# A change to a kernel

A Trainium2 kernel in raw Bass. Each change is traced through the code before it is run; then its result is given, and at the end why.

## The inputs

From the reference program:

~~~python
D_MODEL = 1024
BATCH = 1
SEQ = 256
DEPTH = 1
SSD_D_INNER = 1024
SSD_HEAD_DIM = 64
SSD_HEADS = SSD_D_INNER // SSD_HEAD_DIM
SSD_GROUPS = 2
SSD_STATE = 128
SSD_CONV = 4
SSD_CHUNK = 128
SSD_CONV_DIM = SSD_D_INNER + 2 * SSD_GROUPS * SSD_STATE
ATTN_HEAD_DIM = 128
ATTN_HEADS_PER_GROUP = 4
DILATED_GROUPS = ((128, 1), (512, 4), (2048, 16))
ATTN_HEADS = ATTN_HEADS_PER_GROUP * len(DILATED_GROUPS)
ATTN_WIDTH = ATTN_HEADS * ATTN_HEAD_DIM
ATTN_OUT_WIDTH = ATTN_HEADS_PER_GROUP * ATTN_HEAD_DIM
POOL_WINDOWS = (2, 4, 8, 16)
POOL_WIDTH = 1024
POOL_GROUP_WIDTH = POOL_WIDTH // len(POOL_WINDOWS)
N_BRANCHES = 3
D_FF = 4 * D_MODEL
EPS = 1e-6
IN_SIZES = (SSD_D_INNER, SSD_CONV_DIM, SSD_HEADS, ATTN_WIDTH, ATTN_WIDTH, ATTN_WIDTH, POOL_WIDTH, N_BRANCHES * D_MODEL)
IN_WIDTH = SSD_D_INNER + SSD_CONV_DIM + SSD_HEADS + 3 * ATTN_WIDTH + POOL_WIDTH + N_BRANCHES * D_MODEL
DEPTH_2 = 2
HEAD_DIM = 64
A_Q_HEADS = 8
A_KV_HEADS = 2
WINDOW = 128
N_BUCKETS = 32
def setup_inputs(seed=0):
    out = dict(first_inputs(seed))
    for name, value in second_inputs(seed + 1).items():
        if name != "x":
            out[name + "_2"] = value
    return out
def setup_inputs(seed=0):
    import zlib
    import numpy as np
    out = dict(_drawn_inputs(seed))
    spreads = {}
    factors = {'conv_b': 8.0,
     'd_skip': 6.009,
     'ssd_norm_w': 3.493,
     'q_norm_w': 7.292,
     'k_norm_w': 6.938,
     'pool_scale': 3.257,
     'rel_bias_2': 3.86,
     'norm_mix_w_2': 5.2,
     'norm_ffn_w_2': 6.277,
     'final_norm_w_2': 25.036,
     'attn_sinks_2': 48.611,
     'dn_norm_w_2': 8.0,
     'lru_conv_b_2': 39.894,
     'lru_gate_a_b_2': 200.0,
     'lru_gate_x_b_2': 64.0,
     'moe_router_b_2': 28.536}
    for name, (base, spread) in spreads.items():
        noise = np.random.default_rng([zlib.crc32(name.encode()), seed]).standard_normal(out[name].shape)
        drawn = base * np.exp(spread * noise) if base else spread * noise
        out[name] = jnp.asarray(drawn.astype(out[name].dtype))
    for name, factor in factors.items():
        out[name] = (out[name] * factor).astype(out[name].dtype)
    return out
~~~

## The kernel

This version passes the check below. Parts that the changes do not touch are left out, as marked.

~~~python
import math
from contextlib import ExitStack
import numpy as np
import concourse.bass as bass
from concourse import mybir
P = 128
F32 = mybir.dt.float32
F32R = mybir.dt.float32r
ACT = mybir.ActivationFunctionType
ALU = mybir.AluOpType
AX = mybir.AxisListType
D = 1024
S = 256
KT = D // P
TT = S // P
# ... lines 16 to 23 left out
EXPERTS = 8
# ... lines 25 to 35 left out
def constant_columns():
# ... lines 37 to 39 left out
    parts = {
# ... lines 41 to 102 left out
RING = 3
# ... lines 104 to 106 left out
LATER_STAGES = ("ff1", "ff2", "ffn", "ffn_down", "cd_xy", "cd_y", "cd_sc", "cd_out")
SPLIT_STAGES = ("q", "k", "v", "gate_attn", "attn_out", "u", "gp_a", "gp_b", "pool_out", "dt", "xbc", "z", "gate_ssd", "ssd_out",
                "mix_out") + LATER_STAGES
SPLIT_UNITS = (0, 1, 3, 4)
class Plan:
# ... lines 112 to 115 left out
        self.parts = []
        self.parts_of = []
    def add(self, name, chunks):
        self.stage[name] = (len(self.chunks), self.steps)
        for pieces, kt, n, steps in chunks:
            self.steps += steps
            per = PART // n
            first = len(self.parts)
            if name in SPLIT_STAGES:
                self.parts += [(len(self.chunks), k, min(k + per, kt)) for k in range(0, kt, per)]
            self.parts_of.append(range(first, len(self.parts)))
            self.chunks.append((pieces, kt, n, self.steps))
    def released(self, q):
        chunk = self.parts[q][0]
# ... lines 130 to 176 left out
    both = []
# ... lines 178 to 202 left out
        self.eng, self.step, self.count, self.last = eng, step, {}, None
    def __call__(self, ins, sem=None):
        sem = sem or self.step
        ins.then_inc(sem, 1)
        self.count[sem.name] = self.count.get(sem.name, 0) + 1
        self.last = (sem, self.count[sem.name])
    def settle(self):
        self.eng.wait_ge(*self.last)
# ... lines 211 to 217 left out
FH, FT, FP = 2048, 13312, 15360
XN, EG, EH, ES, ESEL, EY, MO, FROW, ECHOICE = 10240, 12288, 13312, 14336, 15360, 16128, 17152, 18176, 10240
DOUT, DQKV, DKB, DGS, WRAW = 0, 2048, 5120, 6144, 7168
WS, WPT, T5_OFF, WQ, WK, WV = 10276, 12324, 14372, 16420, 17444, 17956
# ... lines 222 to 230 left out
LH = LOUT
ARENA = 19456
XN_OF = (13312, 0, 0, 14372, 0, XN)
H_OF = {0: 16384, 1: 2048, 3: 10240, 4: 2048}
# ... lines 235 to 243 left out
SUMS_AT = {2: 5, 4: 1}
def build(nc, w, consts_dram, const_at, out, scratch):
    with ExitStack() as ctx:
        def sb(name, *shape):
            return ctx.enter_context(nc.sbuf_tensor(name, [P, *shape], F32))
        sems = {}
        def sem(name):
            if name not in sems:
                sems[name] = ctx.enter_context(nc.semaphore(name))
            return sems[name]
# ... lines 254 to 257 left out
        gain = sb("gain", D)
# ... lines 259 to 262 left out
        router = sb("router", KT, EXPERTS)
# ... lines 264 to 266 left out
        h_low = ctx.enter_context(nc.sbuf_tensor("h_low", [P, KT, S], F32R))
        with ExitStack() as early:
            part_high = early.enter_context(nc.sbuf_tensor("part_high", [P, HIGHS, PART], F32R))
            slab, ada, arena_t, ring, hT = (
                early.enter_context(nc.sbuf_tensor(name, [P, *shape], F32))
# ... lines 272 to 274 left out
        with ExitStack() as rounded:
            _, arena_split, ring_low, h_high = (
                rounded.enter_context(nc.sbuf_tensor(name, [P, *shape], F32R))
# ... lines 278 to 283 left out
        def split_sb(name, *shape):
            return ctx.enter_context(nc.sbuf_tensor(name, [P, *shape], F32R))
# ... lines 286 to 291 left out
        ps = ctx.enter_context(nc.psum_tensor("ps", [P, 8, 512], F32))
        A = alloc_views(arena_t)
        slab_a = A(SLAB_AT, 3, 2 * D)
        slab_b = slab[:].rearrange("p a n -> p (a n)").rearrange("p (a n) -> p a n", n=D)
        TABLES = {"pool": ("pool_first0", "dist00", POOL_AT), "dist": ("dist00", "bucket_line", DIST_AT)}
# ... lines 297 to 299 left out
        def table(name):
            first, _, at = TABLES[name[:4]]
            o, n = const_at[name]
            return arena_t[:, at + o - const_at[first][0]:at + o - const_at[first][0] + n]
        def split_views(q):
            chunk, k0, k1 = plan.parts[q]
# ... lines 306 to 314 left out
        ident, ones = con("ident"), con("ones")
# ... lines 316 to 337 left out
        lin_done = sem("lin_done")
# ... lines 339 to 343 left out
        def lin0(name):
            return plan.stage[name][1]
# ... lines 346 to 365 left out
        def _(sp):
# ... lines 367 to 379 left out
            for i, (pieces, kt, n, _) in enumerate(plan.chunks):
# ... lines 381 to 390 left out
                for name, stage in (("dist", "k"), ("pool", "pool_mix")):
                    if i == plan.stage[stage][0]:
                        first, end, at = TABLES[name]
# ... lines 394 to 450 left out
        def _(pool):
            first = ada_w[0].rearrange("(p k) n -> p k n", p=P)
# ... lines 453 to 470 left out
            for k in range(KT):
                if k >= 3:
                    pool.wait_ge(sem("slab_used"), 2 * KT + k - 2)
# ... lines 474 to 479 stand in the diff
                pool.dma_start(ada[0:1, :], src.rearrange("(a n) -> a n", a=1)).then_inc(sem("ada_bias"), 16)
                for j in range(2 * KT):
# ... lines 482 to 525 left out
        def _(pe):
            def weights(name, c):
                i = plan.stage[name][0] + c
# ... lines 529 to 538 stand in the diff
                n = wt.shape[2]
                for t in range(TT):
                    if g >= 4:
                        pe.wait_ge(evacuated, g - 3)
                    for k in range(KT):
                        mm = pe.matmul(ps[:, g % 4, 0:n], lhs[:, k, t * P:(t + 1) * P], wt[:, k, :],
# ... lines 545 to 556 left out
            def feature_chunk(name, c, bank, first_of=None):
                for q, k0, k1, w_, last in parts_of(name, c):
                    tiles = w_[0].shape[2] // P
                    for x_, y_ in TERMS:
                        if y_:
                            pe.wait_ge(sem("low_part"), q + 1)
                        if first_of is not None and (x_, y_) != (0, 1):
                            done = 4 * SPLIT_UNITS.index(first_of) + (k1 + 1) // 2
                            pe.wait_ge(sem("h_low" if x_ else "h_high"), done)
                        for j in range(tiles):
                            for k in range(k0, k1):
                                end = last and (y_, k) == (1, k1 - 1) and (j % 2 == 1 or j == tiles - 1)
                                mm = pe.matmul(ps[:, bank + j // 2, (j % 2) * S:(j % 2 + 1) * S],
                                               w_[y_][:, k - k0, j * P:(j + 1) * P], h_split[x_][:, k, :],
                                               start=(x_ + y_ + k + j % 2 == 0), stop=end)
                                if end:
                                    mm.then_inc(lin_done, 1)
                    if not last:
                        mm.then_inc(sem("part_done"), 1)
            def token_part(name, c, i, outs, terms=TERMS):
                chunk = plan.stage[name][0] + c
# ... lines 578 to 581 left out
                last = q == plan.parts_of[chunk][-1]
# ... lines 583 to 598 left out
            def down_parts(name, n_chunks, lhs, ready, unit, k_of=lambda k: k):
# ... lines 600 to 606 left out
                for c in range(n_chunks):
                    kept = []
                    size = plan.chunks[plan.stage[name][0] + c][1]
                    if unit and c == SUMS_AT.get(unit, n_chunks - 1):
                        pe.wait_ge(*{1: (sem("y_low"), 8), 2: (sem("ff_relu"), 16), 4: (sem("sw_product"), 11),
                                     5: (sem("cd_out1"), 14)}[unit])
                        turn_modulation(unit)
                    for q, k0, _, w_, last in parts_of(name, c):
                        pe.wait_ge(sem("low_part"), q + 1)
                        ready(k_of(n))
                        if c < n_chunks - 1 or k0 < size - 2:
# ... lines 618 to 624 left out
                            if unit and SUMS_AT.get(unit) == c and q == plan.parts_of[plan.stage[name][0] + c][0]:
                                pe.wait_ge(sem("mod_taken"), unit + 2)
                                modulation_gain()
# ... lines 628 to 630 left out
                for t in range(TT):
                    for h in range(2):
                        for j, (w_, k) in enumerate(kept):
                            mm = terms(w_, k, t, h, False, j == 1)
                            if (t, h, j) == (1, 1, 0):
                                mm.then_inc(sem("part_done"), 1)
# ... lines 637 to 648 stand in the diff
            def turn_modulation(u):
                pe.wait_ge(sem("ada_ready"), u + 3)
                for j in range(2 * KT):
                    mm = pe.transpose(ps[:, j // 4, (j % 4) * P:(j % 4 + 1) * P], ada[:, j * P:(j + 1) * P], ident)
# ... lines 653 to 664 left out
                mm.then_inc(sem("mod_summed"), 1)
            def modulation_gain(bank=2):
                for h in range(2):
# ... lines 668 to 683 stand in the diff
                pe.matmul(ps[:, 6 + h % 2, 0:383], A(LINE_LHS, 8, P)[0:33, h, :], A(BUCKET_AT, 383)[0:33, :],
                          start=True, stop=True).then_inc(sem("line_mm"), 1)
            pe.wait_ge(sem("operand_ready"), OPERAND_READY["line_lhs"])
# ... lines 687 to 689 left out
            for i, n in enumerate(row_n):
                mm = pe.transpose(ps[:, 2, i * P:i * P + n], A(ROWS_AT, 3, P)[0:n, i, :], ident[0:n, 0:n])
            mm.then_inc(sem("line_mm"), 1)
            turn_normed(0)
# ... lines 694 to 698 left out
            pe.wait_ge(sem("mod_taken"), 2)
# ... lines 700 to 787 left out
            for c in range(KT):
                g, bank, o = c // 2, 4 + c // 2, (c % 2) * S
# ... lines 790 to 799 left out
            wt = weights("pool_mix", 0)
# ... lines 801 to 820 left out
            pe.matmul(ps[:, 5, 32:48], con("after"), dtA[:, 0, :], start=True, stop=True).then_inc(sem("product_done"), 1)
# ... lines 822 to 911 left out
            for t in range(TT):
                pe.wait_ge(sem("operand_ready"), OPERAND_READY[f"mix_done{t}"])
                for k in range(KT):
                    mm = pe.transpose(ps[:, 2 * t + k // 4, (k % 4) * P:(k % 4 + 1) * P],
                                      A(0, TT, D)[:, t, k * P:(k + 1) * P], ident)
                mm.then_inc(sem("product_done"), 1)
            mixT = halves(MIXT, KT)
            down_parts("mix_out", 2, lambda x_, k: mixT[x_][:, k, :],
                       lambda k: pe.wait_ge(sem("y_low"), 7 + k // 4), 1)
            turn_normed(1)
            for c in range(8):
                if c >= 2:
                    pe.wait_ge(sem("ff_relu"), 2 * c - 2)
                if c == 1:
                    pe.wait_ge(sem("gain_out"), 1)
# ... lines 927 to 936 stand in the diff
                mm = pe.matmul(ps[:, 2, 0:S], wt[:, k, 0:P], hT[:, k, :], start=(k == 0), stop=(k == KT - 1))
            mm.then_inc(lin_done, 1)
            for t in range(TT):
                for k in range(KT):
                    mm = pe.matmul(ps[:, 3, t * P:(t + 1) * P], hT[:, k, t * P:(t + 1) * P], wt[:, k, P:2 * P],
                                   start=(k == 0), stop=(k == KT - 1))
                mm.then_inc(lin_done, 1)
            wt = ring[:, plan.stage["kva"][0] % RING, 2 * D:2 * D + 128].rearrange("p (k n) -> p k n", n=16)
# ... lines 945 to 951 left out
            def window_scores(i):
                t, par = i // 2, i % 2
                n, lo = (t + 1) * P, 64 * par
                if t == 0:
                    pe.wait_ge(sem("ab_out1"), 4)
# ... lines 957 to 963 left out
            def window_turn(i):
# ... lines 965 to 970 left out
                for b in range(4 * (t + 1)):
                    bank = 4 + par if t == 0 else 4 + b // 4
# ... lines 973 to 987 left out
            for g in range(6):
                if g % 2 == 0:
                    wt = weights("qkv_b", g // 2)
                pe.wait_ge(sem("ab_out1"), g + 1 if g < 2 else g + 3)
# ... lines 992 to 1041 left out
            def pair_products(t):
                tok = slice(t * P, (t + 1) * P)
                for a in range(4):
                    for par in range(2):
                        lo, bank = 64 * par, 4 - 4 * par
# ... lines 1047 to 1052 left out
            def turn_inverse(l, b):
# ... lines 1054 to 1056 left out
                for a in range(4):
                    sl = slice(a * P, (a + 1) * P)
# ... lines 1059 to 1067 left out
            pe.wait_ge(sem("ab_out1"), 10)
# ... lines 1069 to 1079 left out
            wt = weights("gate_b", 0)
# ... lines 1081 to 1085 left out
            for l in range(1, len(LEVELS)):
                for b in range(4):
                    pe.wait_ge(sem("dn_T"), 4 * (l - 1) + b + 1)
                    for a in range(4):
                        sl = slice(a * P, (a + 1) * P)
                        mm = pe.matmul(ps[:, U_BANK[b], sl], LQ[b][:, a, 1, :], T[:, b, sl], start=True, stop=True)
                    mm.then_inc(sem("dn_u"), 1)
                for b in range(4):
# ... lines 1094 to 1100 left out
                    for a in range(4):
                        sl = slice(a * P, (a + 1) * P)
# ... lines 1103 to 1182 left out
            for t in range(TT):
                if t == 1:
                    window_out(slice(10, 16)).then_inc(lin_done, 1)
# ... lines 1186 to 1190 left out
            wt = weights("ab_out", 1)
            for t in range(TT):
                pe.wait_ge(sem("ob_out"), t + 1)
                for h in range(2):
                    for k in range(4):
                        mm = pe.matmul(ps[:, 4 + 2 * t + h, :], abT[:, 4 + k, t * P:(t + 1) * P],
                                       wt[:, k, h * 512:(h + 1) * 512], start=False, stop=(k == 3))
                    if t + h < 2:
                        mm.then_inc(sem("down_out"), 1)
            mm.then_inc(lin_done, 1)
            turn_normed(3)
            for c in range(6):
                for kind in range(2):
                    if c >= 1:
                        pe.wait_ge(sem("sw_silu") if kind == 0 else sem("sw_product"), 2 * c)
                    if (c, kind) == (0, 1):
                        pe.wait_ge(sem("gain_out"), 3)
                    feature_chunk("ffn", 2 * c + kind, 2 * kind, first_of=None if c + kind else 3)
            sw_hidden = halves(FH, 22)
            down_parts("ffn_down", 6, lambda x_, k: sw_hidden[x_][:, k, :], lambda k: pe.wait_ge(sem("pair_split"), PAIRS0["sw"] + k // 2 + 1), 4)
            turn_normed(4)
            xcc = A(LX, KT, S)
            def lru_product(name, g0):
                wt = weights(name, 0)
                for g in range(g0, g0 + 4):
                    if g >= 4:
                        pe.wait_ge(sem("lru_gate"), 2 * (g - 3))
                    for i in range(2):
                        n = 2 * (g % 4) + i
                        mm = pe.matmul(ps[:, 4 + g % 4, i * S:(i + 1) * S], wt[:, n, :], xcc[:, n, :],
                                       start=True, stop=True)
                    mm.then_inc(lin_done, 1)
            for c in range(7):
# ... lines 1224 to 1228 left out
                if c == 4:
                    lru_product("lru_x", 4)
                if c == 1:
                    pe.wait_ge(sem("gain_out"), 4)
                name, first = (("cd_xy", 0), ("cd_y", 3), ("cd_sc", 4))[(c >= 3) + (c >= 4)]
# ... lines 1234 to 1245 stand in the diff
            mask = A(MO, TT, EXPERTS)
            pe.matmul(ps[:, 1, 0:8], con("until"), mask[:, 0, :], start=True, stop=True)
# ... lines 1248 to 1322 left out
        def _(act):
            L = Lane(act, sem("act_step"))
            eps = con("eps")
            def f(o, i, fn, s=None, **kw):
                L(nc.scalar.activation(o, i, fn, **kw), s)
            def copy(o, i, s=None):
                L(nc.scalar.copy(o, i), s)
# ... lines 1330 to 1337 left out
            def half_squares(u, t, h):
                sl = slice(h * 512, (h + 1) * 512)
# ... lines 1340 to 1347 left out
            def turned_odd(u, t, tiles=range(1, KT, 2)):
                dst = A(H_OF[u], KT, S) if u in H_OF else hT
                act.wait_ge(sem("h_turned"), TT * u + t + 1)
                for k in tiles:
                    f(dst[:, k, t * P:(t + 1) * P], ps[:, 4 * t + k % 2, (k // 2) * P:(k // 2 + 1) * P], ACT.Identity,
                      sem("h_odd") if u or k >= 4 else None, scale=shift[:, u % 2, k:k + 1],
                      bias=shift[:, u % 2, KT + k:KT + k + 1])
            def h_high(u, r):
                two = slice(2 * r, 2 * r + 2)
# ... lines 1357 to 1376 stand in the diff
                copy(gain[:], ps[:, 2:4, :].rearrange("p a n -> p (a n)"), sem("gain_out"))
            def feed(i, a=0, b=4):
                for q in plan.parts_of[i][a:b]:
                    if q == plan.parts_of[i][0]:
                        act.wait_ge(w_landed[i % RING], landed_at[i])
                    if q >= HIGHS:
                        name, n = plan.released(q - HIGHS)
                        act.wait_ge(sem(name), n)
                    whole, high, _ = split_views(q)
                    copy(high, whole, sem("high_part"))
# ... lines 1387 to 1392 left out
            f(small[:, 608:624], spread[:, 96:112], ACT.Silu, sem("act_params"))
# ... lines 1394 to 1409 left out
            act.wait_ge(sem("mod_taken"), 1)
# ... lines 1411 to 1418 left out
            act.wait_ge(sem("mod_taken"), 2)
# ... lines 1420 to 1422 left out
            for r in range(2, 4):
                act.wait_ge(sem("h_even"), r + 1)
# ... lines 1425 to 1479 left out
            for c in range(2):
                for t in range(TT):
                    sl = gate[:, t, c * 512:(c + 1) * 512]
# ... lines 1483 to 1596 left out
            for t in range(TT):
                f(z_[:, t, 512:1024], z_[:, t, 512:1024], ACT.Silu, sem("z_out"))
# ... lines 1599 to 1605 left out
            for t in range(TT):
                act.wait_ge(lin_done, lin0("gate_ssd") + t + 1)
# ... lines 1608 to 1635 left out
            ff1, ff2, ffn, ffn_down, cd_xy, cd_y, cd_sc, cd_out = (plan.stage[name][0] for name in LATER_STAGES)
# ... lines 1637 to 1641 left out
            feed(ff1, 0, 2)
            norm_stage(1)
            feed(ff1, 2)
            for c in range(8):
                feed(ff1 + c + 1, 0, 3)
                for g in (2 * c, 2 * c + 1):
                    act.wait_ge(lin_done, lin0("ff1") + g + 1)
                    if g >= 4:
                        act.wait_ge(sem("pair_split"), g - 3)
                    f(A(0, 4, 512)[:, g % 4, :], ps[:, g % 4, :], ACT.Relu, sem("ff_relu"))
                feed(ff1 + c + 1, 3)
                if c:
                    ff_high(c - 1)
            ff_high(7)
            for c in range(1, 8):
                feed(ff2 + c)
            norm_stage(2)
            copy(ident16, ident)
# ... lines 1660 to 1666 stand in the diff
                for half in range(2):
                    copy(kdup[64 * half:64 * half + 64, kv, :], ps[64 * kv:64 * kv + 64, 2, 0:S],
                         sem("ab_out1") if (kv, half) == (1, 1) else None)
            act.wait_ge(lin_done, lin0("kva") + 3)
            copy(A(WV, TT * P), ps[:, 3, 0:S], sem("ab_out1"))
# ... lines 1672 to 1679 left out
            def raw_copy(g):
                act.wait_ge(lin_done, lin0("qkv_b") + g + 1)
                copy(pair(raw, g)[:, :, 3:259], ps[:, g % 2, :].rearrange("p (a b) -> p a b", a=2), sem("ab_out1"))
            def conv_silu(g):
                act.wait_ge(sem("conv"), XBC_TILES + g + 1)
                f(flat(pair(qkvT, g)), flat(pair(qkvT, g)), ACT.Silu, sem("conv_silu"))
# ... lines 1686 to 1763 left out
            for t in range(TT):
                f(A(DGS, TT, 512)[:, t, :], A(DGS, TT, 512)[:, t, :], ACT.Silu, sem("gate_silu"))
# ... lines 1766 to 1795 left out
            feed(ffn)
# ... lines 1797 to 1801 left out
            for c in range(6):
                feed(ffn + 2 * c + 1, 0, 3)
                for j in range(2 if c < 5 else 1):
                    act.wait_ge(lin_done, lin0("ffn") + 4 * c + j + 1)
                    g = 2 * c + j
                    if g >= 4:
                        act.wait_ge(sem("sw_product"), g - 3)
                    f(A(FT, 4, 512)[:, g % 4, :], ps[:, j, :], ACT.Silu, sem("sw_silu"))
                feed(ffn + 2 * c + 1, 3)
                feed(ffn + 2 * c + 2, 0, 3)
                if c:
                    sw_high(c - 1)
                feed(ffn + 2 * c + 2, 3)
            sw_high(5)
            for c in range(1, 6):
                feed(ffn_down + c)
            feed(cd_xy, 0, 2)
            norm_stage(4)
            feed(cd_xy, 2)
            raw = A(LRAW, 8, 259)
            def lru_sigmoid(name, ns):
                for n in ns:
                    act.wait_ge(lin_done, lin0(name) + n // 2 + 1)
# ... lines 1825 to 1830 left out
            for c in range(7):
# ... lines 1832 to 1854 left out
                    for i in range(2):
                        cd_high(i + 1, A(LH + 512 * i, 512), 2 * i)
                for j in range(2):
                    g = 2 * c + j
                    act.wait_ge(lin_done, plan.chunks[cd_chunks[c]][3] - 1 + j)
                    two = ps[:, g % 4, :].rearrange("p (a b) -> p a b", a=2)
                    if g < 4:
                        copy(raw[:, 2 * g:2 * g + 2, 3:259], two, sem("cd_out1"))
                    elif g < 8:
                        f(A(LY, KT, S)[:, 2 * g - 8:2 * g - 6, :], two, ACT.Gelu_apprx_tanh, sem("cd_out1"))
                    else:
                        copy(A(LB, 12, S)[:, 2 * g - 16:2 * g - 14, :], two, sem("cd_out1"))
# ... lines 1867 to 1874 left out
            act.wait_ge(sem("x_scaled"), TT * 6)
# ... lines 1876 to 1922 left out
        def _(dve):
# ... lines 1924 to 1926 left out
            def tt(o, a, b, op, s=None):
                L(V.tensor_tensor(o, a, b, op), s)
# ... lines 1929 to 1935 left out
            def copy(o, i, s=None):
                L(V.tensor_copy(o, i), s)
# ... lines 1938 to 1942 left out
                copy(shift[:, 0, KT + 4 * h:KT + 4 * h + 4], ps[:, 3 - h, four], sem("mod_taken"))
# ... lines 1944 to 1972 left out
            def slab_add(u, j):
                i = (u - 1) * 2 * KT + j
                if j == 0:
                    dve.wait_ge(sem("ada_bias"), 16 * u)
                dve.wait_ge(sem(f"slab_full{j % 2}"), 16 * (i // 2 + 1))
                L.settle()
                k = 608 + 8 * (u >= 2) + j // 2
                half = ada[:, (j % 2) * SLAB_PART:(j % 2 + 1) * SLAB_PART]
                stt(half, slab[:, j % 2, :], small[:, k:k + 1], half, ALU.mult, ALU.add, sem("slab_used"))
# ... lines 1982 to 1984 left out
            def modulation_take(u, norm_w):
# ... lines 1986 to 1991 left out
                copy(shift[:, u % 2, KT:2 * KT], sums[:, 0:KT], sem("mod_taken"))
# ... lines 1993 to 1996 left out
            def norm_apply(u, t):
                ts(A(XN_OF[u], TT, D)[:, t, :], x[:, t, :], small[:, 602 + t:603 + t], ALU.mult, s=sem("x_scaled"))
            def turned_even(u, t, tiles=range(0, KT, 2)):
                dst = A(H_OF[u], KT, S) if u in H_OF else hT
                dve.wait_ge(sem("h_turned"), TT * u + t + 1)
                L.settle()
                for k in tiles:
                    ts(dst[:, k, t * P:(t + 1) * P], ps[:, 4 * t + k % 2, (k // 2) * P:(k // 2 + 1) * P],
                       shift[:, u % 2, k:k + 1], ALU.mult, shift[:, u % 2, KT + k:KT + k + 1], ALU.add,
                       s=sem("h_even"))
            def h_lows(u, pairs):
                for r in pairs:
                    dve.wait_ge(sem("h_high"), 4 * SPLIT_UNITS.index(u) + r + 1)
                    two = slice(2 * r, 2 * r + 2)
                    tt(h_split[1][:, two, :], A(H_OF[u], KT, S)[:, two, :], h_split[0][:, two, :].bitcast(F32),
                       ALU.subtract, sem("h_low"))
            def feed(i, a=0, b=4):
                for q in plan.parts_of[i][a:b]:
                    dve.wait_ge(sem("high_part"), q + 1)
                    whole, high, low = split_views(q)
                    tt(low, whole, high.bitcast(F32), ALU.subtract, sem("low_part"))
            def flat(a):
                return a.rearrange("p a b -> p (a b)")
            def hidden_low(name, g, src):
# ... lines 2021 to 2044 stand in the diff
                for t in range(TT):
                    for h in range(2):
                        sl = slice(h * 512, (h + 1) * 512)
                        if t + h < 2 and i:
                            dve.wait_ge(sem("down_out"), 3 * i + 2 * t + h + 1)
                        else:
                            dve.wait_ge(lin_done, done)
                        tt((tmp or mix)[:, t, sl], gate[:, t, sl], ps[:, 4 + 2 * t + h, :], ALU.mult)
                    L.settle()
                    if i:
                        tt(mix[:, t, :], mix[:, t, :], tmp[:, t, :], ALU.add, sem("operand_ready") if i == 2 else None)
# ... lines 2056 to 2089 left out
            def conv(raw, dst, taps, wname, stride, tiles, s=None, bias=None):
                L.settle()
                for c in range(tiles):
                    for j in range(taps):
                        wc = col(wname, j * stride + c)
                        src = raw[:, c, j:j + S]
                        last = j == taps - 1
# ... lines 2097 to 2272 left out
            def y_sum(t):
                dve.wait_ge(sem("ydiag_mm"), 4 * t + 4)
                for h in range(2):
                    sl = slice(h * 512, (h + 1) * 512)
# ... lines 2277 to 2308 left out
            for t in range(TT):
                for g in range(2):
                    sl = slice(g * 512, (g + 1) * 512)
# ... lines 2312 to 2327 left out
            branch(2, sem("gs_out"), lin0("ssd_out") + 2, A(SXC, TT, D))
# ... lines 2329 to 2336 left out
            feed(mo, 2)
            feed(mo + 1)
# ... lines 2339 to 2346 stand in the diff
                feed(ff1 + c + 1, 0, 3)
                for g in (2 * c, 2 * c + 1):
                    dve.wait_ge(sem("ff_relu"), g + 1)
                    tt(tmp[:, g % 4, :], tmp[:, g % 4, :], tmp[:, g % 4, :], ALU.mult, sem("ff_square"))
                feed(ff1 + c + 1, 3)
                if c:
                    for g in (2 * c - 2, 2 * c - 1):
                        hidden_low("ff", g, tmp[:, g % 4, :])
                slab_add(2, c)
# ... lines 2356 to 2375 left out
            dve.wait_ge(lin_done, lin0("kva") + 5)
# ... lines 2377 to 2422 left out
                dve.wait_ge(sem("ab_out1"), 4 + g + 1)
# ... lines 2424 to 2475 left out
            def masked_pair(b):
                bank = 4 - 4 * (b % 2)
# ... lines 2478 to 2557 left out
            for c in range(6):
# ... lines 2559 to 2563 left out
                for j in range(2 if c < 5 else 1):
                    g = 2 * c + j
                    dve.wait_ge(sem("sw_silu"), g + 1)
                    dve.wait_ge(lin_done, lin0("ffn") + (4 * c + 2 + j + 1 if c < 5 else 4 * c + 2))
                    tt(fp[:, g % 4, :], A(FT, 4, 512)[:, g % 4, :], ps[:, 2 + j, :], ALU.mult, sem("sw_product"))
                feed(ffn + 2 * c + 2, 3)
                for j in range(min(3 * c, 2 * c + 4), min(3 * c + 3, 2 * c + 6)):
                    slab_add(4, j)
            slabs_end()
            hidden_low("sw", 10, fp[:, 2, :])
            for c in range(1, 6):
# ... lines 2575 to 2586 stand in the diff
            def conv_tile(c):
                for j in range(4):
                    wc = col("lru_conv_w_2", 8 * j + c)
                    src = raw[:, c, j:j + S]
                    if j == 0:
                        ts(xcc[:, c, :], src, wc, ALU.mult, col("lru_conv_b_2", c), ALU.add)
                    else:
                        L.settle()
# ... lines 2595 to 2601 stand in the diff
            for c in range(7):
                after = cd_chunks[c + 1]
                if c == 4:
# ... lines 2605 to 2627 left out
                if c == 5:
# ... lines 2629 to 2631 left out
                    for i in range(4):
# ... lines 2633 to 2636 left out
                        two = A(LH + 512 * i, 512)
                        tt(two, two, A(LY + 512 * i, 512), ALU.mult, sem("cd_product"))
# ... lines 2639 to 2663 left out
            for j in range(12, 16):
                slab_add(5, j)
# ... lines 2666 to 2670 left out
            residual(5, A(LI, TT, D), lin0("cd_out") + 6)
            dve.wait_ge(sem("routed"), 1)
            lg = small[:, 504:520].rearrange("p (t e) -> p t e", t=2)
            eq = small[:, 520:536].rearrange("p (t e) -> p t e", t=2)
# ... lines 2675 to 2681 stand in the diff
                L(V.tensor_reduce(top[i], lg, AX.X, ALU.max))
                L.settle()
                tt(eq, lg, top[i].unsqueeze(2).broadcast_to([P, 2, 8]), ALU.is_equal)
# ... lines 2685 to 2747 left out
            def copy_output(n_done, moved):
                dve.wait_ge(lin_done, n_done)
                dve.wait_ge(sem("rows_moved"), moved)
                for h in range(2):
                    sl = slice(h * 512, (h + 1) * 512)
# ... lines 2753 to 2790 left out
            first, second = small[:, 574:576], small[:, 500:502]
# ... lines 2792 to 2835 left out
~~~

## The check

Each version is built for the chip and then run in the instruction-level simulator with its race detector on. The run must end, and the outputs must be finite and agree with the reference within bounds. A version can fail by a data race, a semaphore race, a deadlock, NaN or inf, wrong values, a read of memory that it has not written, or a refusal by the build. The simulator fills memory that was never written with NaN and refuses most reads of bytes that still belong to an earlier tile.

## Change 1, to the kernel above

~~~diff
--- before.py
+++ after.py
@@ -474,6 +474,8 @@
                 pool.dma_start(slab_b[:, k % 3, :], first[:, k, 2 * D:SLAB]).then_inc(sem(f"slab_in{k % 3}"), 16)
             for u in range(1, UNITS):
                 pool.wait_ge(sem("mod_summed"), 2 * u + 1)
+                if u in (2, 4):
+                    pool.wait_ge(sem("h_low"), 4 * SPLIT_UNITS.index(u - 1) + 4)
                 nc.gpsimd.memset(ada[:], 0.0).then_inc(sem("ada_clear"), 1)
                 pool.wait_ge(sem("ada_clear"), u + 1)
                 src = ada_b[u // 2][(u % 2) * SLAB:(u % 2 + 1) * SLAB]
@@ -529,10 +531,8 @@
                 pieces, kt, n, _ = plan.chunks[i]
                 pe.wait_ge(w_landed[i % RING], landed_at[i])
                 return ring[:, i % RING, 0:kt * n].rearrange("p (k n) -> p k n", n=n)
-            def h_ready(u, k):
-                if k == 0:
-                    pe.wait_ge(sem("h_odd"), u * KT)
-                pe.wait_ge(sem("h_odd" if k % 2 else "h_even"), u * KT + k // 2 + 1)
+            def h_ready(u, t, k):
+                pe.wait_ge(sem("h_odd" if k % 2 else "h_even"), u * KT - 4 + 4 * t + k // 2 + 1)
             def token_product(name, evacuated, lhs=hT, g0=0):
                 g = g0
                 wt = weights(name, 0)
@@ -637,12 +637,10 @@
                         if t + h < 2:
                             mm.then_inc(sem("down_out"), 1)
                 mm.then_inc(lin_done, 2 if name == "cd_out" else 1)
-            def feature_pair(wt, j, bank, rhs=hT, first_of=None):
+            def feature_pair(wt, j, bank, rhs=hT):
                 tiles = min(2, wt.shape[2] // P - 2 * j)
                 for i in range(tiles):
                     for k in range(KT):
-                        if first_of is not None and i == 0:
-                            h_ready(first_of, k)
                         mm = pe.matmul(ps[:, bank, i * S:(i + 1) * S], wt[:, k, (2 * j + i) * P:(2 * j + i + 1) * P],
                                        rhs[:, k, :], start=(k == 0), stop=(k == KT - 1))
                 mm.then_inc(lin_done, 1)
@@ -668,16 +666,19 @@
                     mm = pe.matmul(ps[:, bank + h, :], ones, ada[:, 2 * D + h * 512:2 * D + (h + 1) * 512],
                                    start=True, stop=True)
                 mm.then_inc(sem("mod_summed"), 1)
+            def turn_token(u, t):
+                src = A(XN_OF[u], TT, D)
+                pe.wait_ge(sem("x_scaled"), TT * u + t + 1)
+                for k in range(KT):
+                    mm = pe.transpose(ps[:, 4 * t + k % 2, (k // 2) * P:(k // 2 + 1) * P], src[:, t, k * P:(k + 1) * P],
+                                      ident)
+                mm.then_inc(sem("h_turned"), 1)
             def turn_normed(u):
-                src = A(XN_OF[u], TT, D)
+                if u and u not in SUMS_AT:
+                    pe.wait_ge(sem("mod_taken"), u + 2)
+                    modulation_gain()
                 for t in range(TT):
-                    pe.wait_ge(sem("x_scaled"), TT * u + t + 1)
-                    for k in range(KT):
-                        mm = pe.transpose(ps[:, 4 * t + k % 2, (k // 2) * P:(k // 2 + 1) * P], src[:, t, k * P:(k + 1) * P],
-                                          ident)
-                    mm.then_inc(sem("h_turned"), 1)
-                    if t == 0 and u and u not in SUMS_AT:
-                        modulation_gain()
+                    turn_token(u, t)
             def bias_line(h):
                 if h >= 2:
                     pe.wait_ge(sem("bias_line"), h - 1)
@@ -927,10 +928,21 @@
                 feature_chunk("ff1", c, 2 * (c % 2), first_of=None if c else 1)
             ff_hidden = halves(FH, 32)
             down_parts("ff2", 8, lambda x_, k: ff_hidden[x_][:, k, :], lambda k: pe.wait_ge(sem("pair_split"), k // 2 + 1), 2)
-            turn_normed(2)
+            turn_token(2, 0)
             wt = weights("qa", 0)
-            for j in range(2):
-                feature_pair(wt, j, j, first_of=None if j else 2)
+            for t in range(TT):
+                for j in range(2):
+                    for i in range(2):
+                        for k in range(KT):
+                            if i + j == 0:
+                                h_ready(2, t, k)
+                            mm = pe.matmul(ps[:, 6 + j, i * S + t * P:i * S + (t + 1) * P],
+                                           wt[:, k, (2 * j + i) * P:(2 * j + i + 1) * P], hT[:, k, t * P:(t + 1) * P],
+                                           start=(k == 0), stop=(k == KT - 1))
+                    if t:
+                        mm.then_inc(lin_done, 1)
+                    elif j == 0:
+                        turn_token(2, 1)
             wt = weights("kva", 0)
             pe.wait_ge(sem("gain_out"), 2)
             for k in range(KT):
@@ -1234,12 +1246,15 @@
                 feature_chunk(name, c - first, 2 * (c % 2), first_of=None if c else 4)
             pe.wait_ge(sem("lru_gate"), 16)
             down_parts("cd_out", 3, cd_tile, lambda k: pe.wait_ge(sem("pair_split"), PAIRS0["cd"] + k // 2 + 1), 5)
-            turn_normed(5)
+            pe.wait_ge(sem("mod_taken"), 7)
+            modulation_gain()
+            turn_token(5, 0)
             for t in range(TT):
                 for k in range(KT):
-                    if t == 0:
-                        h_ready(5, k)
-                    mm = pe.matmul(ps[:, 0, t * 8:(t + 1) * 8], hT[:, k, t * P:(t + 1) * P], router[:, k, :],
+                    if (t, k) == (0, 4):
+                        turn_token(5, 1)
+                    h_ready(5, t, k)
+                    mm = pe.matmul(ps[:, 6, t * 8:(t + 1) * 8], hT[:, k, t * P:(t + 1) * P], router[:, k, :],
                                    start=(k == 0), stop=(k == KT - 1))
             mm.then_inc(sem("routed"), 1)
             pe.wait_ge(sem("vector2"), 4)
@@ -1357,20 +1372,24 @@
                 copy(h_split[0][:, two, :], A(H_OF[u], KT, S)[:, two, :], sem("h_high"))
             def norm_stage(u):
                 root_table()
+                act.wait_ge(sem("mod_taken"), u + 2)
                 for t in range(TT):
                     for h in range(2):
+                        if u not in H_OF and (t, h) == (1, 1):
+                            turned_odd(u, 0)
                         act.wait_ge(sem("x_added"), 4 * (u - 1) + 2 * t + h + 1)
                         half_squares(u, t, h)
-                act.wait_ge(sem("mod_taken"), u + 2)
-                turned_odd(u, 0)
                 if u in H_OF:
-                    for r in range(5):
-                        if r < 4:
-                            turned_odd(u, 1, (2 * r + 1,))
-                        if r:
-                            act.wait_ge(sem("h_odd"), u * KT + r)
-                            act.wait_ge(sem("h_even"), u * KT + r)
-                            h_high(u, r - 1)
+                    order = ((0, 1), (0, 3), (1, 1), 0, (1, 3), 1, (0, 5), (1, 5), 2, (0, 7), (1, 7), 3)
+                    turned = 0
+                    for step in order:
+                        if step in range(4):
+                            act.wait_ge(sem("h_odd"), u * KT - 4 + turned)
+                            act.wait_ge(sem("h_even"), u * KT + step + 1)
+                            h_high(u, step)
+                        else:
+                            turned_odd(u, step[0], step[1:])
+                            turned += 1
                 else:
                     turned_odd(u, 1)
                 act.wait_ge(sem("mod_summed"), 2 * u + 3)
@@ -1660,7 +1679,7 @@
             copy(causal16, con("causal64_neg"), sem("act_params"))
             for j in range(2):
                 act.wait_ge(lin_done, lin0("qa") + j + 1)
-                copy(A(WQ, 2, 512)[:, j, :], ps[:, j, :], sem("ab_out1"))
+                copy(A(WQ, 2, 512)[:, j, :], ps[:, 6 + j, :], sem("ab_out1"))
             act.wait_ge(lin_done, lin0("kva") + 1)
             kdup = A(WK, 2, S)
             for kv in range(2):
@@ -2021,24 +2040,38 @@
                 high, low = (flat(a[:, 2 * g:2 * g + 2, :]) for a in halves(FH, {"ff": 32, "sw": 22}[name]))
                 dve.wait_ge(sem("pair_cast"), PAIRS0[name] + g + 1)
                 tt(low, src, high.bitcast(F32), ALU.subtract, sem("pair_split"))
-            def residual(u, tmp, last):
-                for t in range(TT):
-                    for h in range(2):
-                        sl = slice(h * 512, (h + 1) * 512)
-                        if t + h < 2:
-                            dve.wait_ge(sem("down_out"), 9 + 3 * (u - 1) + 2 * t + h + 1)
-                        else:
-                            dve.wait_ge(lin_done, last)
-                        tt(tmp[:, t, sl], gain[:, sl], ps[:, 4 + 2 * t + h, :], ALU.mult)
-                        L.settle()
-                        tt(x[:, t, sl], x[:, t, sl], tmp[:, t, sl], ALU.add, sem("x_added"))
-                    if t:
-                        turned_even(u, 0)
+            def residual(u, tmp, last, chunk=None, parts=()):
+                def add(t, h):
+                    sl = slice(h * 512, (h + 1) * 512)
+                    if t + h < 2:
+                        dve.wait_ge(sem("down_out"), 9 + 3 * (u - 1) + 2 * t + h + 1)
+                    else:
+                        dve.wait_ge(lin_done, last)
+                    tt(tmp[:, t, sl], gain[:, sl], ps[:, 4 + 2 * t + h, :], ALU.mult)
+                    L.settle()
+                    tt(x[:, t, sl], x[:, t, sl], tmp[:, t, sl], ALU.add, sem("x_added"))
+                def norm(t):
                     norm_rstd(u, t)
                     norm_apply(u, t)
-                turned_even(u, 1)
+                add(0, 0)
+                add(0, 1)
+                add(1, 0)
                 if u in H_OF:
-                    h_lows(u, range(4))
+                    add(1, 1)
+                    norm(0)
+                    norm(1)
+                    turned_even(u, 0)
+                    turned_even(u, 1)
+                    for r in range(4):
+                        h_lows(u, (r,))
+                        if r in parts:
+                            feed(chunk, r, r + 1)
+                else:
+                    norm(0)
+                    add(1, 1)
+                    turned_even(u, 0)
+                    norm(1)
+                    turned_even(u, 1)
             def branch(i, s, done, tmp=None, gated=4):
                 mix, gate = A(0, TT, D), A(2048, TT, D)
                 dve.wait_ge(s, gated)
@@ -2339,8 +2372,8 @@
             ff1, ff2, ffn, ffn_down, cd_xy, cd_y, cd_sc, cd_out = (plan.stage[name][0] for name in LATER_STAGES)
             cd_chunks = [cd_xy, cd_xy + 1, cd_xy + 2, cd_y, cd_sc, cd_sc + 1, cd_sc + 2, cd_out]
             modulation_take(1, col("norm2_w", 0, 8))
-            feed(ff1, 0, 2)
-            residual(1, A(4096, TT, D), lin0("mix_out") + 2)
+            feed(ff1, 0, 1)
+            residual(1, A(4096, TT, D), lin0("mix_out") + 2, ff1, (1,))
             feed(ff1, 2)
             tmp = A(0, 4, 512)
             for c in range(8):
@@ -2575,12 +2608,12 @@
                 feed(ffn_down + c)
                 if c == 1:
                     modulation_take(4, col("norm_mix_w_2", 8, 8))
-                if c >= 2:
+                if 2 <= c < 5:
                     slab_add(5, 2 * c - 4)
                     slab_add(5, 2 * c - 3)
-            feed(cd_xy, 0, 2)
-            residual(4, A(0, TT, D), lin0("ffn_down") + 6)
+            residual(4, A(0, TT, D), lin0("ffn_down") + 6, cd_xy, (0, 1))
             feed(cd_xy, 2)
+            slab_add(5, 6)
             raw, xcc = A(LRAW, 8, 259), A(LX, KT, S)
             L.settle()
             L(V.memset(raw[:, :, 0:3], 0.0))
@@ -2595,7 +2628,7 @@
                         stt(xcc[:, c, :], src, wc, xcc[:, c, :], ALU.mult, ALU.add)
             R, I_, Aa, H = (A(o, KT, S) for o in (LR, LI, LA, LH))
             If, Hf, Rf, Af = (A(o, KT * S) for o in (LI, LH, LR, LA))
-            slab_at = (8, 9, 9, 9, 10, 10, 10, 12)
+            slab_at = (7, 9, 9, 9, 10, 10, 10, 12)
             def cd_low(n, src, k):
                 dve.wait_ge(sem("pair_cast"), PAIRS0["cd"] + n)
                 tt(cd_tiles(1, k, k + 2), src, cd_tiles(0, k, k + 2).bitcast(F32), ALU.subtract, sem("pair_split"))
@@ -2675,7 +2708,7 @@
             rank = con("eight_down").unsqueeze(1).broadcast_to([P, 2, 8])
             pick = [small[:, 536 + 16 * i:552 + 16 * i].rearrange("p (t e) -> p t e", t=2) for i in range(2)]
             top, best = [small[:, 568 + 2 * i:570 + 2 * i] for i in range(2)], small[:, 572:574]
-            tt(lg, ps[:, 0, 0:16].rearrange("p (t e) -> p t e", t=2),
+            tt(lg, ps[:, 6, 0:16].rearrange("p (t e) -> p t e", t=2),
                spr("moe_router_b_2").unsqueeze(1).broadcast_to([P, 2, 8]), ALU.add)
             L.settle()
             for i in range(2):
~~~

### Trace

1. Hunks in diff order.
 - Pool: for u in (2, 4), a wait on `h_low` (8, 12) before the `ada` memset.
 - `h_ready` gains a token argument; semaphores `h_odd`, `h_even`.
 - `feature_pair` loses `first_of` and its waits.
 - `turn_token(u, t)` is split out. `turn_normed` now waits `mod_taken` and runs `modulation_gain` (banks 2, 3) first for units other than 0 outside `SUMS_AT`.
 - qa is split by token and moved to banks 6, 7, with `turn_token(2, 1)` in the middle.
 - Unit 5: gain first, router product in bank 6, `turn_token(5, 1)` at (t, k) = (0, 4).
 - ACT `norm_stage`: earlier `mod_taken` wait, and a new order of `turned_odd` and `h_high` for `H_OF` units.
 - ACT reads qa from `6 + j`.
 - DVE `residual`: new order, `feed` mixed with `h_lows`.
 - ff1 and cd_xy feeds moved; `slab_add(5, 6)` and 7 moved.
 - Router read from bank 6.

2. Pool wait. Could it close a cycle? `h_lows` gives four increments per split unit; units 0 and 1 make 8, unit 3 makes 12. These come inside `residual(1)` and `residual(3)`, and the printed path to them (`x_added`, `x_scaled`, `h_turned`, `h_high`) uses nothing from the next `ada` load. `slab_add(2, c)` follows `residual(1)` on DVE. No cycle appears.

3. `h_ready` counts. Unit u adds four even and four odd increments per token for u >= 1, starting from u*KT - 4. For u = 2, t = 0: k = 0 needs `h_even` 13, k = 7 needs `h_odd` 16; t = 1: k = 0 needs 17, k = 7 needs 20. Each number is exactly that tile's own increment.

4. qa in banks 6, 7. DVE runs `add(0,0)`, `add(0,1)`, `add(1,0)`, `norm(0)`, `add(1,1)`, `turned_even(2, 0)`. `add` settles after its PSUM read, so `h_even` 13 implies banks 6 and 7 have been read. Groups run one after another, k = 0..7, so a later `start` clears bits only of finished groups. `turn_token(2, 1)` writes banks 4, 5, which `add(0, *)` read before x_scaled 6. `lin_done` still rises twice, at t = 1, once for bank 6 and once for bank 7, matching ACT's `lin0("qa") + j + 1`. The a/b product after kva is left out; its bank cannot be checked.

5. qkv_b into banks 0, 1: these now hold token 0's transposes, not qa. PE has waited every `h_even` and `h_odd` of token 0 by then, so those reads are over.

6. Deadlock question for non-`H_OF` units. ACT calls `turned_odd(u, 0)` before `half_squares(1, 1)`; that needs `h_turned` 2u+1, so x_scaled 2u+1, so DVE `norm(0)`, which stands before `add(1,1)`. Then `norm(1)` follows `turned_even(u, 0)`, and PE reaches `turn_token(u, 1)` with nothing of token 1 needed earlier. The chain advances.

7. Unit 5. `mod_taken` 7 is two for unit 0 and one for each of units 1 to 5. Gain goes to banks 2, 3. `turn_token(5, 1)` interrupts the group in bank 6 but writes banks 4, 5, so that group's bits stay. DVE reads bank 6 after `routed`.

8. ACT order for `H_OF` units: (0,1), (0,3), (1,1), then `h_high` 0, (1,3), `h_high` 1, (0,5), (1,5), `h_high` 2, (0,7), (1,7), `h_high` 3. Operand readiness: `h_high` 0 waits `h_odd` u*KT - 1 (three tiles) and `h_even` u*KT + 1; tiles 0 and 1 of both tokens are there. `h_high` 1 has (0,3), (1,3); `h_high` 2 has (0,5), (1,5) with six turned; `h_high` 3 has eight. The data copied into `h_split[0]` is complete each time.

9. Does the order still protect the PSUM the transposes sit in? `turned_odd(u, 0)` reads `ps[:, 4 * t + k % 2, (k // 2) * P:...]`: token 0's odd tiles are in bank 1, tile 5 at columns 256:384 and tile 7 at 384:512. The removed code ran all of `turned_odd(u, 0)` before the first `h_high`. Now `h_high` 0 and 1 are signalled while tiles 5 and 7 are still unread.

10. Who writes bank 1 next? After `turn_normed(1)`, PE runs `feature_chunk("ff1", 0, 0, first_of=1)`, writing `ps[:, bank + j // 2, (j % 2) * S:...]`. ACT drains ff1 as two banks per chunk (`ps[:, g % 4, :]`, g = 2c, 2c+1), so there are four tiles: j = 0, 1 in bank 0; j = 2, 3 in bank 1.

11. What does PE wait for? `start=(x_ + y_ + k + j % 2 == 0)` makes (0,0) the opening term. Its wait is `done = 4 * SPLIT_UNITS.index(first_of) + (k1 + 1) // 2`. The feeds cut ff1 at 3 of 4, so a part holds two k: k1 = 2, done = 4 + 1 = 5. That is met by unit 1's `h_high` 0. After four matmuls in bank 0, j = 2 with `start` writes bank 1 columns 0:256, and j = 3 writes 256:512.

12. Does another wait close it? `low_part` is asked only when `y_` is set, in a later term. `high_part` for ff1's first parts comes from `feed(ff1, 0, 2)`, before `norm_stage(1)`. `gain_out` is waited only at c == 1. `parts_of` is left out, but no printed semaphore for part 0 stands after (0,5) and (0,7). With part 1, `done` is 6, again before (0,5). The even side is safe: `h_even` u*KT + 1 implies all four even tiles of token 0 were read from bank 0.

13. So PE writes of bank 1 and ACT reads of tiles 5 and 7 in bank 1 are unordered. The Trainium skill's PSUM page says any two engines on one bank and quadrant at once collide, even on different columns; here the columns are the same too. ACT still has (1,3), a semaphore wait and a 512-column copy before (0,5), so PE very likely arrives first. Units 3 (`ffn`, bank 0) and 4 (`cd_xy`, bank 0) repeat the pattern.

14. Remaining places. `low_part` order stays 0, 1, 2, 3 for ff1 and cd_xy. `slab_add(5, ...)` runs 0..5, 6, then 7 and 8 if `slab_at` bounds each trip as before; that loop is left out.

15. Forecast: the earliest fault is in unit 1, bank 1, ACT's late odd tiles of token 0 against ff1's first chunk. Nothing printed orders them, so the race detector should report it; wrong values would be only the consequence.

Verdict before the run: it fails with a data race (chance of passing: 8 in 100).

### Result

The version failed with a data race.

~~~text
PsumBankConflict: PSUM bank conflict (core 0): Activation READ(ps) and the earlier PE WRITE(ps) both use PSUM bank 1, partitions 0-31, and nothing orders them: the earlier instruction is PE instruction #2239 and engine Activation is only synchronized with PE instructions through #2231.
Prior Instruction I-3884 :  PE Matmult out=[dt.float32@ps_set+768:[[4096, 128], [1, 256]]] in=[dt.float32r@h_high_set+256:[[2048, 128], [1, 256]], dt.float32r@part_high_set+1920:[[4096, 128], [1, 128]]] start_tensor_calc=False stop_tensor_calc=False tile_size=(128, 128) tile_position=(0, 0) 
Current Instruction I-10250 : ACT Activation wait:S[h_turned]>=3 out=[dt.float32@arena_set+3328:[[19456, 128], [1, 128]]] in=[dt.float32@ps_set+768:[[4096, 128], [1, 128]], dt.float32@shift_set+29:[[32, 128], [1, 1]], dt.float32@shift_set+21:[[32, 128], [1, 1]], 0] func=ActivationFunctionType.Identity  update:S[h_odd]++1
~~~

## Trying a fix

Steps 9 to 13 found it. `ps_set+768` is bank 1, column 256: #2239 is j = 3 of ff1's first chunk, and the Activation, with `h_turned` 3 and `shift_set+21`, is token 0's tile 5. `h_high` 0 must follow all token 0 tiles; the shared `order` also mends units 3 and 4.

~~~diff
--- before.py
+++ after.py
@@ -1381,5 +1381,5 @@
                         half_squares(u, t, h)
                 if u in H_OF:
-                    order = ((0, 1), (0, 3), (1, 1), 0, (1, 3), 1, (0, 5), (1, 5), 2, (0, 7), (1, 7), 3)
+                    order = ((0, 1), (0, 3), (0, 5), (0, 7), (1, 1), 0, (1, 3), 1, (1, 5), 2, (1, 7), 3)
                     turned = 0
                     for step in order:
~~~

Before `h_high` 0, five tiles are turned, so ACT waits `h_odd` u*KT + 1, which covers every token 0 read of bank 1. PE's wait on `h_high` then orders its writes after them. Token 1's late tiles sit in bank 5, which the first chunks leave alone. The moved turns need only `h_turned` 2u + 1, so no cycle arises. The main risk is a hidden fault: the left-out a/b product may collide with qa in banks 6 and 7. Chance of passing: 82 in 100.

The patched version passed the check.

The run confirms that one `order` line clears the check; the patched version was not run on a chip. It cures the race in units 1, 3 and 4, giving up part of the early start: `h_high` 0, and PE's bank 0 matmuls too, now follow `(0, 5)` and `(0, 7)`. `h_high` 0 still stands before `(1, 3)`, which the removed loop ran first. "`h_high` 0 must follow" is too strong: with change 1's order, a PE wait on `h_odd` u*KT + 3 before its first write to bank 1 would also order the two, since `(0, 7)` is the seventh tile turned there. A wait on u*KT would not, since it is met by `(1, 3)`. The a/b product collision was a guess at left-out lines; no fault showed.

## Why change 1 failed

A semaphore that says an operand is ready also frees a PSUM bank only if it is raised after the bank's last read. The old `norm_stage` ran all of `turned_odd(u, 0)` before any `h_high`, so PE's operand wait covered those reads as well. The result on a chip could be wrong too: by the skill page of step 13, the colliding read mostly gets wrong data. A write landing first replaces the tile anyway.

The trace in hindsight. Steps 9 to 11 decided it, and they hold.

Step 11 inferred two k per part from the feed cuts, and step 12 had `parts_of` left out. The matmul in the message, k = 1 and j = 3, has no order to ACT, so neither gap hid a wait that orders the two.

Step 13's repeat in units 3 and 4 was not reached by the failing run, which stopped in unit 1. The patched version removes it through the shared `order`. Step 4's left-out bank after kva and step 14's left-out loop showed no fault in the passing run, which keeps those lines.

To carry over. When copies that signal a consumer are moved ahead of some PSUM reads, list the banks those late reads still occupy. Check that each of the consumer's PSUM writes avoids them or is ordered after the last read, not merely after its operand is ready.
